# Two modulated blocks mixing attention, gated recurrence, state space, pooling and experts

A Trainium2 kernel in raw Bass, and a series of changes to it. Each change is traced through the code, then its result is given.

SP streams weight units through the four-slot `raw` ring and modulation rows through the four-slot `ada_ring`. Each weight unit is split into a high and a low part before TensorE multiplies with it, and `lo_ready` releases both the multiply and the next load. TensorE fills two PSUM rings of four banks: ScalarE drains nearly all of `psA`, and VectorE drains `psD`, with `a_ready`, `a_drained`, `d_ready` and `d_drained` as the counts. VectorE also reduces each modulation row in `ada_block`, raising `ada_used` so that SP may refill the slot. Every engine follows its own fixed program, so each wait must match a count that the programs really reach.

## The inputs

The reference program's inputs, by name, type and shape:

~~~text
x: float32 [1, 256, 1024]
c: float32 [1, 1024]
positions: int32 [1, 256]
ada_w: float32 [1, 1024, 6144]
ada_b: float32 [1, 6144]
norm1_g: float32 [1, 1024]
norm2_g: float32 [1, 1024]
normf_g: float32 [1024]
w_in: float32 [1, 1024, 5640]
b_in: float32 [1, 5640]
conv_w: float32 [1, 4, 1024]
conv_b: float32 [1, 1024]
m_norm_g: float32 [1, 512]
p_mlstm: float32 [1, 512, 1024]
p_moba: float32 [1, 512, 1024]
w_out: float32 [1, 1024, 1024]
w_gate: float32 [1, 1024, 2816]
w_up: float32 [1, 1024, 2816]
w_down: float32 [1, 2816, 1024]
c_2: float32 [1, 1024]
w_ada_2: float32 [1, 1024, 6144]
b_ada_2: float32 [1, 6144]
norm_mix_2: float32 [1, 1024]
norm_ffn_2: float32 [1, 1024]
w_in_2: float32 [1, 1024, 3088]
pool_w_2: float32 [1, 4, 128, 128]
pool_b_2: float32 [1, 4, 128]
pool_scale_2: float32 [1, 4, 128]
conv_w_2: float32 [1, 4, 1536]
conv_b_2: float32 [1, 1536]
dt_bias_2: float32 [1, 16]
a_log_2: float32 [1, 16]
d_skip_2: float32 [1, 16]
ssd_norm_2: float32 [1, 1024]
w_out_2: float32 [1, 1536, 1024]
w_query_2: float32 [1, 1024, 2048]
sub_keys1_2: float32 [1, 8, 128, 128]
sub_keys2_2: float32 [1, 8, 128, 128]
expert_down_2: float32 [1, 16384, 1024]
expert_up_2: float32 [1, 16384, 1024]
norm_final_2: float32 [1024]
~~~

## The kernel

This version passes the check below. Parts that the changes do not touch are left out, as marked.

~~~python
from contextlib import ExitStack, contextmanager
import concourse.bass as bass
from concourse import mybir
F32 = mybir.dt.float32
F32R = mybir.dt.float32r
I32 = mybir.dt.int32
U32 = mybir.dt.uint32
ALU = mybir.AluOpType
ACT = mybir.ActivationFunctionType
AX = mybir.AxisListType
P = 128
T = 256
NT = T // P
D = 1024
KC = D // P
MH, MD = 4, 128
AH, AD = 8, 64
FF = 2816
FC = FF // P
CONV = 4
SH, SP = 16, 64
SG = 2
POOLS = (2, 4, 8, 16)
NPOOL = len(POOLS)
XBC = 12
MIXC = NPOOL + KC
Z2_Z, Z2_POOL = XBC, XBC + KC
QH, NK, TOPK = 8, 128, 16
EPS = 1e-6
FAR = -1e30
LOWEST = -3.0e38
LATE = 64
EARLY = LATE - 16
MAGIC = 12582912.0
TWO_PI = (6.28125, 0.0019350051879882812, 3.0199157663446432e-07)
PI_BELOW = 3.1415925
Z_MQ, Z_MK, Z_MO, Z_GA, Z_GB, Z_N = 0, 4, 8, 12, 20, 28
TOK_BLOCKS = 4
COLS = {}
for _name, _width in (
    ("ada_b", 48), ("norm1", 8), ("norm2", 8), ("normf", 8), ("b_feat", Z_N), ("conv_w", 32), ("conv_b", 8),
    ("m_norm", 4), ("ada_b2", 48), ("norm_mix", 8), ("norm_ffn", 8), ("norm_final", 8), ("pool_b", 4),
    ("pool_scale", 4), ("conv_w2", 48), ("conv_b2", 12), ("d_skip", 8), ("ssd_norm", 8), ("b_i", 1), ("b_f", 1),
    ("dt_bias", 1), ("a_log", 1), ("inv_freq", 32),
):
    COLS[_name] = (sum(w for _, w in COLS.values()), _width)
NCOLS = sum(w for _, w in COLS.values())
STREAM = (("gates", 1), ("tok", 16), ("feat", 28), ("proj", 8), ("wout", 8), ("gateup", 44), ("down", 22),
          ("dt", 1), ("win2", 24), ("wout2", 12), ("query", 16), ("expert_down", 128), ("expert_up", 128))
UNITS = sum(n for _, n in STREAM)
SLOTS = 4
HALF = 512
RING_A = (("ssq1", 1), ("mixers", 48), ("ssq2", 1), ("gate", 22),
          ("ssqf", 1), ("ssq_mix", 1), ("win2", 20), ("ssd_decay", 20), ("ssq_ssd", 1), ("ssq_ffn", 1), ("query", 16),
          ("experts", 128), ("expert_up", 4), ("ssq_final", 1))
RING_D = (("gates", 1), ("tok", 8), ("gate_cols", 1), ("attn_scores", 8), ("m_decay", 4), ("m_scores", 4),
# ... lines 57 to 59 left out
BANKS = 4
def starts(stages):
    at, n = {}, 0
    for name, count in stages:
        at[name] = n
        n += count
    return at
A_AT, D_AT = starts(RING_A), starts(RING_D)
BESIDE_Z = {8: ("qkT", 0), 9: ("qkT", 2), 10: ("qkT", 4), 11: ("qkT", 6), 17: ("probsT", 0), 18: ("probsT", 2),
            19: ("probsT", 4), 20: ("probsT", 6), 21: ("attn", 0), 22: ("attn", 2)}
MIXER_BANKS = {}
for _u in range(Z_N):
    MIXER_BANKS["z", _u] = A_AT["mixers"] + len(MIXER_BANKS)
    if _u in BESIDE_Z:
        for _k in range(2):
            MIXER_BANKS[BESIDE_Z[_u][0], BESIDE_Z[_u][1] + _k] = A_AT["mixers"] + len(MIXER_BANKS)
def decay_bank(h):
    return A_AT["ssd_decay"] + h + min(h // 2 + 1, NPOOL)
def pool_bank(g):
    return A_AT["ssd_decay"] + 3 * g
class Count:
    def __init__(self):
        self.n = 0
        self.loop = None
    def value(self, back=0):
        return self.n - back if self.loop is None else self.loop + (self.n - back)
# ... lines 86 to 96 left out
    def __init__(self, eng, sem):
        self.eng, self.sem, self.count = eng, sem, Count()
    def __call__(self, ins):
        ins.then_inc(self.sem, 1)
        self.count.n += 1
        self.eng.wait_ge(self.sem, self.count.value())
class Fill:
    def __init__(self, pe, psum, ready, drained):
        self.pe, self.psum, self.ready, self.drained, self.count = pe, psum, ready, drained, Count()
    def bank(self):
        n = self.count.n
        self.count.n += 1
        assert n >= BANKS or self.count.loop is None
        if n >= BANKS:
            self.pe.wait_ge(self.drained, self.count.value(BANKS))
        return self.psum[:, n % BANKS, :]
    def full(self, ins):
        ins.then_inc(self.ready, 1)
class Empty:
    def __init__(self, eng, psum, ready, drained):
        self.eng, self.psum, self.ready, self.drained, self.count = eng, psum, ready, drained, Count()
    def bank(self):
        n = self.count.n
        self.count.n += 1
        self.eng.wait_ge(self.ready, self.count.value())
        return self.psum[:, n % BANKS, :]
    def free(self, ins, settle=False):
        ins.then_inc(self.drained, 1)
        if settle:
            self.eng.wait_ge(self.drained, self.count.value())
def two_mixers_program(nc, x, c, c_2, pos, cols_in, bias_tok, pool_w, keys, ada, ada2, gates, tok, feat, proj,
                       wout, gateup, down, dt, win2, wout2, query, expert_down, expert_up, out):
    with ExitStack() as ctx:
        def sb(name, shape, dt=F32):
            return ctx.enter_context(nc.sbuf_tensor(name, shape, dt))
        sems = {}
        def sem(name):
            if name not in sems:
                sems[name] = ctx.enter_context(nc.semaphore(name))
            return sems[name]
        psA = ctx.enter_context(nc.psum_tensor("psA", [P, BANKS, 512], F32))
        psD = ctx.enter_context(nc.psum_tensor("psD", [P, BANKS, 512], F32))
        MAP = 4096 + 2048 + 2048 + 2048 + 2048 + 4096 + 32768
        sb("map", [P, MAP])
        map_at = nc.sbuf_base - 4 * MAP
        def at_place(name, at, n, dt=F32):
            return nc.alloc_sbuf_tensor_at(name, [P, n], dt, offset=map_at + 4 * at)
        RAW, HI, LO, X_AT, M_AT, H_AT, ARENA = 0, 4096, 6144, 8192, 10240, 12288, 16384
# ... lines 145 to 181 left out
        ADA_SLOTS = 4
        ada_ring = temp(ADA_SLOTS, D)
        c_row = temp(2, D)
        b_tok = temp(TOK_BLOCKS, 512)
        zT = temp(Z_N, T)
        toks = temp(NT, 2 * 512)
        v_tok = temp(NT, 512)
# ... lines 189 to 197 left out
        TOKS_AT = ADA_SLOTS * D + 2 * D + 2048 + Z_N * T
        def split_in(name, at, n):
            return [at_place(name + k, ARENA + at + i * n * T, n * T, F32R)[:, :].rearrange("p (k t) -> p k t", t=T)
                    for i, k in enumerate(("_hi", "_lo"))]
        yaT = part(arena, TOKS_AT, 4, T)
        ymT = part(arena, TOKS_AT + 1024, MH, T)
        PROBS_AT = TOKS_AT + 2048 + 1024 + NT * MH * (MD + 1) + 2048 + 2048 + 2048
# ... lines 205 to 207 left out
        F_AT = ADA_SLOTS * D + 2 * D + 2048
# ... lines 209 to 213 left out
        keysT = part(arena, after, 16, NK)
        z2T = part(arena, after + 2048, 24, T)
        at = after + 2048 + 24 * T
        xbcT = part(arena, at, XBC, T)
# ... lines 218 to 227 left out
        at += KC * T
        pool_wt = part(arena, at, NPOOL, P)
        at += NPOOL * P
        assert at <= 28672
        PADDED = T + 16
        pool_a = part(arena, at, NPOOL, PADDED)
        at += NPOOL * PADDED
        pool_b = part(arena, at, NPOOL, PADDED)
        at += NPOOL * PADDED
        inv_t = part(arena, at, 2, T)
        at += 2 * T
# ... lines 239 to 242 left out
        U = arena[:, :].rearrange("p (e t) -> p e t", t=T)
        def row(i):
            return late[:, i * T:(i + 1) * T]
# ... lines 246 to 277 left out
        ONEHOTS = 4
        hot = part(spare, 0, ONEHOTS, 2, NK)
        def col(name, j=0, n=1, parts=P):
            a, w = COLS[name]
            assert j + n <= w
            return cols[0:parts, a + j:a + j + n]
        def sel(h, heads):
            return ident[0:heads, h:h + 1].broadcast_to([heads, P])
        raw_full = [sem(f"raw_full{s}") for s in range(SLOTS)]
        ada_full = [sem(f"ada_full{s}") for s in range(ADA_SLOTS)]
        hi_ready, lo_ready, half_used, ada_used = sem("hi_ready"), sem("lo_ready"), sem("half_used"), sem("ada_used")
        a_ready, a_drained = sem("a_ready"), sem("a_drained")
        d_ready, d_drained = sem("d_ready"), sem("d_drained")
        block = ctx.enter_context(nc.Block())
        @block.sync
        def _(sp):
# ... lines 294 to 296 left out
            def load(src):
                n = units.n
                units.n += 1
                if n >= SLOTS:
                    v = 2 * (n - SLOTS) + 2
                    sp.wait_ge(lo_ready, v if units.loop is None else units.loop * 2 + v)
                sp.dma_start(raw[:, n % SLOTS * 1024:(n % SLOTS + 1) * 1024], src).then_inc(raw_full[n % SLOTS], 16)
            def load_ada(src):
                n = adas.n
                adas.n += 1
                if n >= ADA_SLOTS:
                    sp.wait_ge(ada_used, adas.value(ADA_SLOTS))
                sp.dma_start(ada_ring[:, n % ADA_SLOTS, :], src).then_inc(ada_full[n % ADA_SLOTS], 16)
            def stream(src, n, beside=None):
                turns, rest = divmod(n, 4)
                with repeat(sp, turns, {units: 4, adas: 4} if beside else {units: 4}) as i:
                    for j in range(4):
                        load(src(i * 4 + j))
                        if beside:
                            load_ada(beside(i * 4 + j))
                for j in range(turns * 4, n):
                    load(src(j))
            for j in range(ADA_SLOTS):
                load_ada(ada[j])
            sp.dma_start(xT[:, :, :], x[:, :, :]).then_inc(sem("x_in"), 16)
            load(gates[0])
            with repeat(sp, 3, {adas: 4}) as i:
                for j in range(4):
                    load_ada(ada[i * 4 + (j + 4)])
            for j in range(3):
                load(tok[j])
            sp.dma_start(pos_i[:, :], pos[:, :]).then_inc(sem("pos_in"), 16)
            sp.dma_start(b_tok, bias_tok.rearrange("a b -> () (a b)").broadcast_to([P, 2048]).rearrange(
                "p (a b) -> p a b", a=TOK_BLOCKS)).then_inc(sem("b_tok_in"), 16)
            sp.dma_start(c_row[:, 1, :], c_2.broadcast_to([P, D])).then_inc(sem("c_in"), 16)
            load(tok[3])
            stream(lambda u: tok[u + 4], 12, lambda u: ada[u + 16])
            stream(lambda u: feat[u], 8, lambda u: ada[u + 28])
            stream(lambda u: feat[u + 8], 4)
            stream(lambda u: feat[u + 12], 16, lambda u: ada2[u])
            stream(lambda u: proj[u], 8, lambda u: ada[u + 36])
            stream(lambda u: wout[u], 4, lambda u: ada[u + 44])
            stream(lambda u: wout[u + 4], 4)
            stream(lambda u: gateup[u], 4)
            with repeat(sp, 5, {units: 8, adas: 4}) as i:
                for j in range(8):
                    load(gateup[i * 8 + (j + 4)])
                    if j % 2 == 1:
                        load_ada(ada2[i * 4 + (j // 2 + 16)])
            stream(lambda u: down[u], 12, lambda u: ada2[u + 36])
            stream(lambda u: down[u + 12], 10)
            load(dt[0])
            stream(lambda u: win2[u], 24)
            sp.wait_ge(d_drained, D_AT["down"] + 4)
            sp.dma_start(pool_wt, pool_w[:, :, :]).then_inc(sem("pool_w_in"), 16)
            sp.dma_start(keysT, keys[:, :, :]).then_inc(sem("keys_in"), 16)
            stream(lambda u: wout2[u], 12)
            stream(lambda u: query[u], 16)
            stream(lambda u: expert_down[u], 128)
            stream(lambda u: expert_up[:, u, :], 128)
            sp.wait_ge(sem("y_ready"), KC)
            sp.dma_start(out[:, :, :], mT[:, :, :]).then_inc(sem("out_stored"), 16)
# ... lines 359 to 383 left out
        def _(act):
            A = Empty(act, psA, a_ready, a_drained)
            own = Own(act, sem("act_own"))
            def silu_c(k):
                act.wait_ge(sem("c_in"), 16 * (k + 1))
                nc.scalar.activation(c_row[:, k, :], c_row[:, k, :], ACT.Silu).then_inc(sem("c_act"), 1)
            silu_c(0)
            halves = Count()
            def next_stage():
                next_stage.n += 1
# ... lines 394 to 404 left out
            def split(n_units=1):
                for _ in range(2 * n_units):
                    split_half()
# ... lines 408 to 451 left out
            def m_silu(first):
                for j in range(first, first + 4):
                    act.wait_ge(sem("conv_ready"), j + 1)
                    nc.scalar.activation(convT[:, j, :], convT[:, j, :], ACT.Silu,
                                         bias=col("conv_b", j)).then_inc(sem("m_qk"), 1)
# ... lines 457 to 464 left out
            def m_decay_exp(first):
                for h in range(first, first + 2):
                    act.wait_ge(sem("m_args"), h + 1)
                    for t in range(NT):
                        a = mw[:, h, 0:T] if t == 0 else mw[:, h, T:3 * P]
                        nc.scalar.activation(a, a, ACT.Exp, bias=m_cols[:, 0, h, t:t + 1]).then_inc(sem("m_w"), 1)
            def z_sigmoid(a, b):
                act.wait_ge(a_drained, MIXER_BANKS["z", b - 1] + 1)
                nc.scalar.activation(zT[:, a:b, :], zT[:, a:b, :], ACT.Sigmoid).then_inc(sem("sig_ready"), 1)
            def m_root():
                act.wait_ge(sem("m_ms"), 1)
                nc.scalar.activation(m_stat[:, 3, :], m_stat[:, 2, :], ACT.Sqrt, bias=eps[:, 0:1],
                                     scale=1.0 / MD).then_inc(sem("m_rms"), 1)
            def upper_y(j):
                nc.scalar.copy(y_hi[:, j, :], ymT[:, j, :] if j < MH else yaT[:, j - MH, :]).then_inc(sem("y_hi"), 1)
            beside = {10: lambda: m_silu(0), 11: lambda: m_silu(4), 12: lambda: softmax_exp(0),
                      13: lambda: softmax_exp(2), 14: lambda: softmax_exp(4), 15: lambda: softmax_exp(6),
                      16: lambda: m_decay_exp(0), 17: lambda: m_decay_exp(2), 19: lambda: z_sigmoid(Z_MO, 14),
                      20: lambda: z_sigmoid(14, 20), 23: m_root, 25: lambda: z_sigmoid(20, 25)}
            for u in range(8, Z_N):
                split_half()
                A.free(nc.scalar.activation(zT[:, u, :], A.bank()[:, 0:T], ACT.Identity,
                                            bias=col("b_feat", u)))
                if u in BESIDE_Z:
                    step, first = BESIDE_Z[u]
                    for j in range(first, first + 2):
# ... lines 491 to 495 left out
                        else:
                            A.free(nc.scalar.copy(yaT[:, j, :], b[:, 0:T]))
                if u in beside:
                    beside[u]()
                if u == 24:
                    act.wait_ge(a_drained, MIXER_BANKS["attn", 3] + 1)
                    for j in range(4):
                        upper_y(MH + j)
                split_half()
            for j in range(MH):
                act.wait_ge(d_drained, D_AT["ymT"] + j + 1)
                upper_y(j)
            z_sigmoid(25, Z_N)
            next_stage()
            def upper_m(j):
                act.wait_ge(sem("merged"), j + 1)
                nc.scalar.copy(h_hi[:, j, :], mT[:, j, :]).then_inc(sem("m_hi"), 1)
# ... lines 513 to 520 left out
            def f_upper(j):
                act.wait_ge(d_drained, j + (D_AT["up"] + 1))
                nc.scalar.copy(f_hi[:, j, :], fT[:, j, :]).then_inc(sem("f_hi"), 1)
            def gate(j):
                split(2)
                A.free(nc.scalar.activation(fT[:, j, :], A.bank()[:, 0:T], ACT.Silu))
# ... lines 527 to 546 left out
            with repeat(act, XBC // 4, {A.count: 4, halves: 8}) as i:
                for j in range(4):
                    split(1)
                    A.free(nc.scalar.copy(z2T[:, i * 4 + j, :], A.bank()[:, 0:T]))
            def xbc_silu(j):
                act.wait_ge(sem("conv2_ready"), j + 1)
                nc.scalar.activation(xbcT[:, j, :], xbcT[:, j, :], ACT.Silu,
                                     bias=col("conv_b2", j)).then_inc(sem("xbc"), 1)
            for j in range(KC):
                if j < KC - 1:
                    split(1)
                A.free(nc.scalar.activation(z2T[:, Z2_Z + j, :], A.bank()[:, 0:T], ACT.Silu))
                if j >= 1:
                    xbc_silu(j - 1)
# ... lines 561 to 564 left out
            for h in range(SH):
                if h % 2 == 0 and h // 2 < NPOOL:
                    A.free(nc.scalar.copy(z2T[:, Z2_POOL + h // 2, :], A.bank()[:, 0:T]))
                if h >= 4:
# ... lines 569 to 576 left out
            for j in range(MIXC):
                if j < NPOOL:
                    act.wait_ge(d_drained, D_AT["pool"] + j + 1)
                else:
                    act.wait_ge(sem("ssd_normed"), j - NPOOL + 1)
                nc.scalar.copy(mix_hi[:, j, :], mixT[:, j, :]).then_inc(sem("mix_hi"), 1)
            next_stage()
# ... lines 584 to 594 left out
            def activate(dst):
                split(1)
                A.free(nc.scalar.activation(dst, A.bank()[:, 0:T], ACT.Gelu))
# ... lines 598 to 623 left out
            def u_upper(j, slot):
                nc.scalar.copy(u_hi[:, slot, :], U[:, j, :]).then_inc(sem("u_hi"), 1)
            def next_expert(j, slot):
                split(1)
                u_upper(j, slot)
# ... lines 629 to 638 left out
            A.count.n += BANKS
            root(xT[:, :, :], U[:, 0:KC, :], D, lambda k: (a_drained, A_AT["expert_up"] + k + 1))
        @block.vector
        def _(dve):
            Dr = Empty(dve, psD, d_ready, d_drained)
            own = Own(dve, sem("dve_own"))
            V = nc.vector
# ... lines 646 to 649 left out
            ada_n = Count()
            def ada_block(which, j):
                n = ada_n.n
                ada_n.n += 1
                s = n % ADA_SLOTS
                at = 16 * (n // ADA_SLOTS + 1)
                dve.wait_ge(ada_full[s], at if ada_n.loop is None else ada_n.loop * 4 + at)
                V.scalar_tensor_tensor(out=ada_ring[:, s, :], in0=ada_ring[:, s, :], scalar=1.0,
                                       in1=c_row[:, which, :], op0=ALU.mult, op1=ALU.mult,
                                       accum_out=mods[:, which, bass.ds(j, 1)]).then_inc(ada_used, 1)
            def ada_bias(which, lo, hi, bias, blocks):
                dve.wait_ge(ada_used, blocks)
                own(V.tensor_tensor(mods[:, which, lo * KC:hi * KC], mods[:, which, lo * KC:hi * KC],
                                    col(bias, lo * KC, (hi - lo) * KC), ALU.add))
            def gains(which, k, vec, name):
                own(V.scalar_tensor_tensor(out=scale_cols[:, k, :], in0=mods[:, which, vec * KC:(vec + 1) * KC],
                                           scalar=1.0, in1=col(name, 0, KC), op0=ALU.add, op1=ALU.mult))
            def inverse_root(name):
                dve.wait_ge(a_drained, A_AT[name] + 1)
                own(V.reciprocal(rinv[:, :], rms[:, :]))
            def scaled(dst, src, gain, signal):
                for j in range(KC):
                    V.scalar_tensor_tensor(out=dst[:, j, :], in0=src[:, j, :], scalar=gain[:, j:j + 1],
                                           in1=rinv[:, :], op0=ALU.mult, op1=ALU.mult).then_inc(sem(signal), 1)
# ... lines 674 to 688 left out
            def lower(dst, src, upper, signal):
                V.tensor_tensor(dst, src, upper.bitcast(F32), ALU.subtract).then_inc(sem(signal), 1)
            dve.wait_ge(sem("c_act"), 1)
            with repeat(dve, 3, {ada_n: 4}) as i:
                for j in range(4):
                    ada_block(0, i * 4 + j)
            inverse_root("ssq1")
            for j in range(12, 16):
                ada_block(0, j)
            ada_bias(0, 0, 2, "ada_b", 16)
            gains(0, 0, 1, "norm1")
# ... lines 700 to 718 left out
            R = slice(0, MH)
# ... lines 720 to 745 left out
            def other_mods(first):
                for j in range(first, first + 4):
                    ada_block(0, j)
            for b in range(2):
                for t in range(NT):
# ... lines 751 to 772 left out
            def convs(j, src, dst, weights, ready, first):
                w = COLS[weights][0]
                for back in range(CONV):
                    for k in range(4):
                        tap = cols[:, bass.ds(j * CONV + (w + k * CONV + CONV - 1 - back), 1)]
                        if back == 0:
                            dve.wait_ge(a_drained, j + (first + k + 1))
                            ins = V.tensor_scalar(dst[:, j + k, :], src[:, j + k, :], tap, None, ALU.mult)
                        else:
# ... lines 782 to 787 left out
                            own.count.n += 1
                        else:
                            ins.then_inc(ready, 1)
            with repeat(dve, 2 * MH // 4, {own.count: 4 * (CONV - 1), ada_n: 4}) as i:
                for k in range(4):
                    ada_block(0, i * 4 + (k + 28))
                convs(i * 4, zT, convT, "conv_w", sem("conv_ready"), A_AT["mixers"])
            b = Dr.bank()
            Dr.free(V.tensor_copy(m_cols.rearrange("p k h t -> p k t h"),
                                  b[:, 0:16].rearrange("p (k t h) -> p k t h", k=2, t=NT)), settle=True)
            dve.sem_inc(sem("m_cols"), 1)
            dve.wait_ge(sem("c_act"), 2)
            for h in range(AH):
                b = Dr.bank()
                own(V.tensor_tensor_reduce(probs[:, h, 0:P], b[:, 0:P], mask_ts[:, P:T], 1.0, LOWEST,
                                           ALU.add, ALU.max, mx[:, 2 * h:2 * h + 1]))
                Dr.free(V.tensor_tensor_reduce(probs[:, h, P:3 * P], b[:, P:3 * P], mask_ts[:, :], 1.0, LOWEST,
                                               ALU.add, ALU.max, mx[:, 2 * h + 1:2 * h + 2]), settle=True)
                if h % 2 == 1:
                    ada_block(1, h // 2)
                if h % 4 == 3:
                    V.tensor_scalar(nmx[:, 2 * h - 6:2 * h + 2], mx[:, 2 * h - 6:2 * h + 2], -(AD ** -0.5), None,
                                    ALU.mult).then_inc(sem("nmx"), 1)
            for h in range(MH):
                b = Dr.bank()
                V.tensor_tensor(mw[:, h, T:3 * P], b[:, P:T], mask_st[:, 0:P], ALU.add)
                Dr.free(V.tensor_tensor(mw[:, h, 0:T], b[:, 0:T], mask_st[:, :], ALU.add), settle=True)
                dve.sem_inc(sem("m_args"), 1)
                ada_block(1, h + 4)
            dve.wait_ge(sem("exps"), AH * NT)
            own(V.reciprocal(rsums, sums))
            for h in range(AH):
                for t in range(NT):
                    p = probs[:, h, 0:P] if t == 0 else probs[:, h, P:3 * P]
                    k = h * NT + t
                    V.tensor_scalar(p, p, rsums[:, k:k + 1], None, ALU.mult).then_inc(sem("probs"), 1)
            for h in range(MH):
                dve.wait_ge(sem("m_w"), 2 * h + 2)
                Dr.free(V.scalar_tensor_tensor(out=mw[:, h, :], in0=Dr.bank()[:, 0:3 * P], scalar=MD ** -0.5,
                                               in1=mw[:, h, :], op0=ALU.mult, op1=ALU.mult))
                ada_block(1, h + 8)
            for h in range(MH):
                Dr.free(V.tensor_copy(nd[:, 2 * h:2 * h + 2, :],
                                      Dr.bank()[:, 0:2 * (MD + 1)].rearrange("p (t d) -> p t d", t=NT)), settle=True)
                ada_block(1, h + 12)
            den = nd[:, :, MD:MD + 1].rearrange("p a b -> p (a b)")
            own(V.scalar_tensor_tensor(out=m_stat[:, 0, :], in0=den, scalar=-1.0, in1=den,
# ... lines 835 to 850 left out
            for h in range(MH):
                Dr.free(V.scalar_tensor_tensor(out=ymT[:, h, :], in0=Dr.bank()[:, 0:T], scalar=col("m_norm", h),
                                               in1=zT[:, Z_MO + h, :], op0=ALU.mult, op1=ALU.mult))
            dve.wait_ge(d_drained, D_AT["ymT"] + MH)
            for n, j in enumerate((4, 5, 6, 7, 0, 1, 2, 3)):
                dve.wait_ge(sem("y_hi"), n + 1)
                lower(y_lo[:, j, :], ymT[:, j, :] if j < MH else yaT[:, j - MH, :], y_hi[:, j, :], "y_lo")
            def lower_m(j):
                dve.wait_ge(sem("m_hi"), j + 1)
                lower(h_lo[:, j, :], mT[:, j, :], h_hi[:, j, :], "m_lo")
            dve.wait_ge(sem("sig_ready"), 4)
            for j in range(KC):
                Dr.free(V.tensor_tensor(mT[:, j, :], Dr.bank()[:, 0:T], zT[:, Z_GA + j, :], ALU.mult))
                Dr.free(V.tensor_tensor(xn[:, j, :], Dr.bank()[:, 0:T], zT[:, Z_GB + j, :], ALU.mult), settle=True)
                V.tensor_tensor(mT[:, j, :], mT[:, j, :], xn[:, j, :], ALU.add).then_inc(sem("merged"), 1)
                ada_block(0, j + 36)
                if j >= 2:
                    lower_m(j - 2)
# ... lines 869 to 871 left out
            def residual(j, bank, gate_col):
                return V.scalar_tensor_tensor(out=xT[:, j, :], in0=bank, scalar=gate_col[:, j:j + 1],
                                              in1=xT[:, j, :], op0=ALU.mult, op1=ALU.add)
            def residual_all(gate_col):
                for k in range(BANKS):
                    b = Dr.bank()
                    residual(2 * k, b[:, 0:T], gate_col)
                    Dr.free(residual(2 * k + 1, b[:, T:2 * T], gate_col), settle=True)
            for j in range(KC):
                if j < 4:
                    ada_block(0, j + 44)
                if j == 4:
                    ada_bias(0, 3, 6, "ada_b", 64)
# ... lines 885 to 887 left out
            def f_lower(j):
                dve.wait_ge(sem("f_hi"), j + 1)
                lower(f_lo[:, j, :], fT[:, j, :], f_hi[:, j, :], "f_lo")
            def up_chunk(j, behind=True):
                b = Dr.bank()
                dve.wait_ge(a_drained, j + (A_AT["gate"] + 1))
                Dr.free(V.tensor_tensor(fT[:, j, :], b[:, 0:T], fT[:, j, :], ALU.mult))
                if behind:
                    f_lower(j - 1)
            up_chunk(0, False)
            up_chunk(1)
            with repeat(dve, 5, {Dr.count: 4, ada_n: 4}) as i:
                for j in range(4):
                    ada_block(1, i * 4 + (j + 16))
                    up_chunk(i * 4 + (j + 2))
            f_lower(FC - 1)
            for j in range(36, 48):
                ada_block(1, j)
            ada_bias(1, 0, 6, "ada_b2", 96)
            residual_all(mods[:, 0, 5 * KC:6 * KC])
# ... lines 908 to 913 left out
            S = slice(0, SH)
# ... lines 915 to 923 left out
            with repeat(dve, XBC // 4, {own.count: 4 * (CONV - 1)}) as i:
                convs(i * 4, z2T, xbcT, "conv_w2", sem("conv2_ready"), A_AT["win2"])
            own(V.memset(inv_t[:, 0, :], 1.0))
            own(V.tensor_tensor_scan(inv_t[:, 1, :], inv_t[:, 0, :], inv_t[:, 0, :], 0.0, ALU.add, ALU.max))
            own(V.memset(pool_a[:, :, 0:16], 0.0))
            own(V.memset(pool_b[:, :, 0:16], 0.0))
            own(V.reciprocal(inv_t[:, 0, :], inv_t[:, 1, :]))
# ... lines 931 to 933 left out
            for j in range(4):
                t, side = divmod(j, 2)
                Dr.free(V.tensor_copy(xs_tok[:, t, side * 512:(side + 1) * 512], Dr.bank()))
            for g in range(SG):
                Dr.free(V.tensor_copy(cbT[:, g, :], Dr.bank()[:, 0:3 * P]), settle=True)
            def ssd_weights(h):
                g = h // (SH // SG)
                dve.wait_ge(a_drained, decay_bank(h) + 1)
                for s, (a, e) in enumerate(((0, T), (T, 3 * P))):
                    w = ssd_w[:, h % 4, a:e]
                    V.scalar_tensor_tensor(out=w, in0=w, scalar=s_cols[:, 1, s, h:h + 1], in1=cbT[:, g, a:e],
                                           op0=ALU.mult, op1=ALU.mult).then_inc(sem("ssd_w"), 1)
            def ssd_out(j):
                Dr.free(V.scalar_tensor_tensor(out=mixT[:, NPOOL + j, :], in0=xbcT[:, j, :], scalar=col("d_skip", j),
                                               in1=Dr.bank()[:, 0:T], op0=ALU.mult, op1=ALU.add), settle=True)
                V.tensor_tensor(mixT[:, NPOOL + j, :], mixT[:, NPOOL + j, :], z2T[:, Z2_Z + j, :],
                                ALU.mult).then_inc(sem("ssd_y"), 1)
            bufs = [pool_a, pool_b]
            def pool_sums(g):
                if g == 0:
                    dve.wait_ge(a_drained, pool_bank(NPOOL - 1) + 1)
                    own(V.tensor_copy(pool_a[:, :, 16:PADDED], z2T[:, Z2_POOL:Z2_POOL + NPOOL, :]))
                w = POOLS[g] // 2
                a, b = bufs[g % 2], bufs[(g + 1) % 2]
                own(V.tensor_tensor(b[:, g:NPOOL, 16:PADDED], a[:, g:NPOOL, 16:PADDED],
                                    a[:, g:NPOOL, 16 - w:PADDED - w], ALU.add))
            def pool_means():
                wins = [bufs[(g + 1) % 2][:, g, 16:PADDED] for g in range(NPOOL)]
                for g, win in enumerate(wins):
                    own(V.scalar_tensor_tensor(out=win, in0=inv_t[:, 0, :], scalar=1.0 / POOLS[g], in1=win,
                                               op0=ALU.max, op1=ALU.mult))
                    V.tensor_tensor(win, win, z2T[:, Z2_POOL + g, :], ALU.subtract).then_inc(sem("pooled"), 1)
            dve.wait_ge(sem("xbc"), XBC)
            for j in range(KC):
                ssd_weights(2 * j)
                ssd_weights(2 * j + 1)
                if j >= 1:
                    ssd_out(j - 1)
                if j >= KC - NPOOL:
                    pool_sums(j - (KC - NPOOL))
            ssd_out(KC - 1)
            pool_means()
            for g in range(NPOOL):
                Dr.free(V.tensor_scalar(mixT[:, g, :], Dr.bank()[:, 0:T], col("pool_b", g), col("pool_scale", g),
                                        ALU.add, ALU.mult))
            def lower_mix(j):
                dve.wait_ge(sem("mix_hi"), j + 1)
                lower(mix_lo[:, j, :], mixT[:, j, :], mix_hi[:, j, :], "mix_lo")
            for j in range(NPOOL):
                lower_mix(j)
            inverse_root("ssq_ssd")
            for j in range(KC + 1):
                if j < KC:
                    y = mixT[:, NPOOL + j, :]
                    V.scalar_tensor_tensor(out=y, in0=y, scalar=col("ssd_norm", j), in1=rinv[:, :], op0=ALU.mult,
                                           op1=ALU.mult).then_inc(sem("ssd_normed"), 1)
                if j >= 1:
                    lower_mix(NPOOL + j - 1)
            residual_all(mods[:, 1, 2 * KC:3 * KC])
            norm_modulated("ssq_ffn", xn2, scale_cols[:, 1, :], mods[:, 1, 3 * KC:4 * KC])
# ... lines 994 to 1057 left out
            def gate_experts(t):
                u = U[:, :, bass.ds(t, 1)].rearrange("p e t -> p (e t)")
                Dr.free(V.tensor_tensor(u, Dr.bank()[:, 0:P], u, ALU.mult))
            late_n = Count()
            def multiply_late(j):
                n = late_n.n
                late_n.n += 1
                dve.wait_ge(a_drained, late_n.value() + (A_AT["experts"] + P - LATE))
                dve.wait_ge(d_drained, Dr.count.value())
                V.tensor_tensor(U[:, j, :], late_act[:, n % 4, :], U[:, j, :], ALU.mult).then_inc(sem("late_used"), 1)
                dve.wait_ge(sem("late_used"), late_n.value())
            for t in range(4):
                one_hots(t)
            dve.wait_ge(a_drained, A_AT["experts"] + P - LATE)
            def four_tokens(t, late):
                for k in range(4):
                    one_hots(t + (k + 4))
                    if k == 3 and late is not None:
                        multiply_late(late)
                    gate_experts(t + k)
# ... lines 1078 to 1090 left out
            def u_lower(j, slot, n):
                dve.wait_ge(sem("u_hi"), n)
                lower(u_lo[:, slot, :], U[:, j, :], u_hi[:, slot, :], "u_lo")
            with repeat(dve, P // 4, {late_n: 0}) as i:
                for j in range(4):
                    u_lower(i * 4 + j, j, i * 4 + (j + 1))
            dve.wait_ge(a_drained, A_AT["expert_up"])
            for k in range(BANKS):
                dve.wait_ge(a_ready, A_AT["expert_up"] + k + 1)
                b = psA[:, (A_AT["expert_up"] + k) % BANKS, :]
                residual(2 * k, b[:, 0:T], mods[:, 1, 5 * KC:6 * KC])
                residual(2 * k + 1, b[:, T:2 * T], mods[:, 1, 5 * KC:6 * KC]).then_inc(a_drained, 1)
            inverse_root("ssq_final")
            scaled(mT, xT, col("norm_final", 0, KC), "y_ready")
        @block.tensor
        def _(pe):
            A = Fill(pe, psA, a_ready, a_drained)
# ... lines 1108 to 1111 left out
            def half():
                n = halves.n
                halves.n += 1
                pe.wait_ge(lo_ready, halves.value())
                s = slice(n % SLOTS * HALF, (n % SLOTS + 1) * HALF)
                return w_hi[:, s], w_lo[:, s]
            def begun(ins):
                if halves.n > 1:
                    ins.then_inc(half_used, 1)
            def stage_ends():
                pe.drain().then_inc(half_used, 1)
# ... lines 1123 to 1136 left out
            def half_blocks(b, w, rhs, first, last, ready=None):
# ... lines 1138 to 1143 left out
                return done
            def unit(R, rhs, ready=None, beside=None):
                b = R.bank()
                for h in range(2):
                    done = half_blocks(b, half(), rhs, 4 * h, h == 1, ready)
                    if h == 1:
                        R.full(done)
                    if beside:
                        beside(h)
            def columns(R, n, rhs, second=None, ends=True, ready=None):
                per = 4 if second is None else 8
                turns, rest = divmod(n, per)
                def body(count, ready=None):
                    for j in range(count):
                        unit(R if second is None or j % 2 == 0 else second, rhs, ready if j == 0 else None)
                if R.count.n < BANKS or ready:
                    turns -= 1
                    body(per, ready)
                counts = {halves: 2 * per, R.count: 4}
                if second is not None:
                    counts[second.count] = 4
                if turns:
                    with repeat(pe, turns, counts):
                        body(per)
                body(rest)
                if ends:
                    stage_ends()
            def row_unit(banks, rhs, first, last, R=None, beside=None):
                for h in range(2):
                    w = half()
                    for k in range(4):
                        n = 4 * h + k
                        done = product(banks[n // 2][:, (n % 2) * T:(n % 2 + 1) * T],
                                       [part_[:, k * P:(k + 1) * P] for part_ in w], rhs,
                                       start=first and n % 2 == 0, stop=last, opens=k == 0)
                        if last and n % 2 == 1:
                            R.full(done)
                    if beside:
                        beside(h)
            def row_blocks(n, rhs, ready):
                banks = [Dr.bank() for _ in range(BANKS)]
                def one(k, first=False, last=False):
                    pe.wait_ge(*ready(k))
                    row_unit(banks, [part_[:, k, :] for part_ in rhs], first, last, Dr)
                one(0, first=True)
                turns, rest = divmod(n - 2, 4)
                with repeat(pe, turns, {halves: 8}) as i:
                    for j in range(4):
                        one(i * 4 + (j + 1))
                for j in range(rest):
                    one(turns * 4 + 1 + j)
                one(n - 1, last=True)
                stage_ends()
            pe.wait_ge(sem("consts"), 1)
            ssq(xn)
            h_parts = (h_hi, h_lo)
            unit(Dr, h_parts, lambda k: (sem("h_lo"), k + 1))
            stage_ends()
            for blk in range(TOK_BLOCKS):
                bs = [Dr.bank() for _ in range(NT)]
                for kc in range(KC):
                    w = half()
                    for t in range(NT):
                        last = product(bs[t], [part_[:, kc, t * P:(t + 1) * P] for part_ in h_parts], w,
                                       start=kc == 0, stop=kc == KC - 1, opens=t == 0)
                        if kc == KC - 1:
                            Dr.full(last)
            stage_ends()
            columns(A, 8, h_parts, ends=False)
            def gate_cols():
                pe.wait_ge(sem("exp_m"), 1)
                b = Dr.bank()
                for k, src in ((0, r_i), (1, r_e)):
                    for t in range(NT):
                        at = (k * NT + t) * MH
                        last = nc.tensor.transpose(b[:, at:at + MH], src[0:MH, t * P:(t + 1) * P],
                                                   ident[0:MH, 0:MH])
# ... lines 1221 to 1229 left out
            def attn_scores(h):
                pe.wait_ge(a_drained, MIXER_BANKS["qkT", 2 * (h // 2) + 1] + 1)
                lo = (h % 2) * AD
                q, k = qkT[lo:lo + AD, 0, h // 2, :], qkT[lo:lo + AD, 1, h // 2, :]
# ... lines 1234 to 1236 left out
            def m_decay(h):
                pe.wait_ge(sem("neg_m"), 1)
                b = Dr.bank()
                Dr.full(mm(b[:, 0:T], sel(h, MH), r_f[0:MH, :], start=True, stop=True))
# ... lines 1241 to 1252 left out
            def attn_out(pr):
                b = A.bank()
                for z in range(2):
                    h = 2 * pr + z
                    pe.wait_ge(a_drained, MIXER_BANKS["probsT", h] + 1)
                    o = b[z * AD:(z + 1) * AD, :]
                    mm(o[:, 0:T], v_tok[:, 0, h * AD:(h + 1) * AD], probsT[:, h, 0:T],
# ... lines 1260 to 1276 left out
            in_ring_d = {9: (attn_scores, 0), 10: (attn_scores, 2), 11: (attn_scores, 4), 12: (attn_scores, 6),
                         13: (m_decay, 0), 14: (m_decay, 2), 16: (m_scores, 0), 17: (m_scores, 2),
                         19: (m_out, 0), 20: (m_out, 2), 25: (turn_y, 0), 26: (turn_y, 2)}
            for u in range(8, Z_N):
                unit(A, h_parts)
                if u == 8:
# ... lines 1283 to 1348 left out
            for j in range(KC + 1):
                if j < NPOOL:
                    unit(A, h_parts)
                    if j == NPOOL - 1:
                        stage_ends()
                if j < KC:
# ... lines 1355 to 1359 left out
            pe.wait_ge(sem("pool_w_in"), 16)
            for g in range(NPOOL):
                pe.wait_ge(sem("pooled"), g + 1)
                b = Dr.bank()
                Dr.full(mm(b[:, 0:T], pool_wt[:, g, :], (pool_b, pool_a)[g % 2][:, g, 16:PADDED],
                           start=True, stop=True))
            row_blocks(MIXC, (mix_hi, mix_lo), lambda k: (sem("mix_lo"), k + 1))
            ssq(xn2)
            pe.wait_ge(sem("keys_in"), 16)
            def key_scores(j):
                pe.wait_ge(a_drained, A_AT["query"] + j + 1)
                b = Dr.bank()
                for t in range(NT):
# ... lines 1373 to 1398 left out
            def two_tokens(_):
                spread()
                spread()
            with repeat(pe, LATE // 4, {halves: 8, A.count: 4, Dr.count: 16, one_hot: 16}):
                for _ in range(4):
                    unit(A, h_parts, beside=two_tokens)
            stage_ends()
            banks = [A.bank() for _ in range(BANKS)]
            def expert(j, n, first=False, last=False):
                pe.wait_ge(sem("u_lo"), n)
                s = j % 4
                row_unit(banks, (u_hi[:, s, :], u_lo[:, s, :]), first, last, A)
            for j in range(4):
                expert(j, j + 1, first=j == 0)
# ... lines 1413 to 1418 left out
def kernel(**inputs):
# ... lines 1420 to 1424 left out
    def chunks(v):
        return v.reshape(-1, P).T
    def columns(w):
        n = w.shape[1] // P
        return np.ascontiguousarray(w.reshape(KC, P, n, P).transpose(2, 1, 0, 3)).reshape(n, P, D)
    def padded(at):
        out = np.zeros((D, P), f32)
        for src, to in at:
            out[:, to:to + src.shape[1]] = src
        return columns(out)
# ... lines 1435 to 1488 left out
    aps = {n: nc.dram_tensor(n, v.shape, mybir.dt.from_np(v.dtype), kind="ExternalInput").ap()
           for n, v in arrays.items()}
    out = nc.dram_tensor("out", (P, KC, T), F32, kind="ExternalOutput").ap()
# ... lines 1492 to 1496 left out
~~~

## The check

Each version is built for the chip and then run in the instruction-level simulator with its race detector on. The run must end, and the outputs must be finite and agree with the reference within bounds. A version can fail by a data race (a PSUM bank conflict among them), a semaphore race, a deadlock, NaN or inf, wrong values, a read of memory that it has not written, or a refusal by the build. The simulator fills memory that was never written with NaN and refuses most reads of bytes that still belong to an earlier tile.

## Change 1, to the kernel above

~~~diff
--- before.py
+++ after.py
@@ -34,7 +34,7 @@
 MAGIC = 12582912.0
 TWO_PI = (6.28125, 0.0019350051879882812, 3.0199157663446432e-07)
 PI_BELOW = 3.1415925
-Z_MQ, Z_MK, Z_MO, Z_GA, Z_GB, Z_N = 0, 4, 8, 12, 20, 28
+Z_MO, Z_GA, Z_GB, Z_N = 8, 12, 20, 28
 TOK_BLOCKS = 4
 COLS = {}
 for _name, _width in (
@@ -949,14 +949,14 @@
                 V.tensor_tensor(mixT[:, NPOOL + j, :], mixT[:, NPOOL + j, :], z2T[:, Z2_Z + j, :],
                                 ALU.mult).then_inc(sem("ssd_y"), 1)
             bufs = [pool_a, pool_b]
-            def pool_sums(g):
-                if g == 0:
-                    dve.wait_ge(a_drained, pool_bank(NPOOL - 1) + 1)
-                    own(V.tensor_copy(pool_a[:, :, 16:PADDED], z2T[:, Z2_POOL:Z2_POOL + NPOOL, :]))
-                w = POOLS[g] // 2
-                a, b = bufs[g % 2], bufs[(g + 1) % 2]
-                own(V.tensor_tensor(b[:, g:NPOOL, 16:PADDED], a[:, g:NPOOL, 16:PADDED],
-                                    a[:, g:NPOOL, 16 - w:PADDED - w], ALU.add))
+            def pool_sums():
+                dve.wait_ge(a_drained, pool_bank(NPOOL - 1) + 1)
+                own(V.tensor_copy(pool_a[:, :, 16:PADDED], z2T[:, Z2_POOL:Z2_POOL + NPOOL, :]))
+                for g in range(NPOOL):
+                    w = POOLS[g] // 2
+                    a, b = bufs[g % 2], bufs[(g + 1) % 2]
+                    own(V.tensor_tensor(b[:, g:NPOOL, 16:PADDED], a[:, g:NPOOL, 16:PADDED],
+                                        a[:, g:NPOOL, 16 - w:PADDED - w], ALU.add))
             def pool_means():
                 wins = [bufs[(g + 1) % 2][:, g, 16:PADDED] for g in range(NPOOL)]
                 for g, win in enumerate(wins):
@@ -969,8 +969,8 @@
                 ssd_weights(2 * j + 1)
                 if j >= 1:
                     ssd_out(j - 1)
-                if j >= KC - NPOOL:
-                    pool_sums(j - (KC - NPOOL))
+                if j == KC - 2:
+                    pool_sums()
             ssd_out(KC - 1)
             pool_means()
             for g in range(NPOOL):
@@ -1168,7 +1168,7 @@
                 body(rest)
                 if ends:
                     stage_ends()
-            def row_unit(banks, rhs, first, last, R=None, beside=None):
+            def row_unit(banks, rhs, first, last, R):
                 for h in range(2):
                     w = half()
                     for k in range(4):
@@ -1178,8 +1178,6 @@
                                        start=first and n % 2 == 0, stop=last, opens=k == 0)
                         if last and n % 2 == 1:
                             R.full(done)
-                    if beside:
-                        beside(h)
             def row_blocks(n, rhs, ready):
                 banks = [Dr.bank() for _ in range(BANKS)]
                 def one(k, first=False, last=False):
@@ -1199,7 +1197,7 @@
             h_parts = (h_hi, h_lo)
             unit(Dr, h_parts, lambda k: (sem("h_lo"), k + 1))
             stage_ends()
-            for blk in range(TOK_BLOCKS):
+            for _ in range(TOK_BLOCKS):
                 bs = [Dr.bank() for _ in range(NT)]
                 for kc in range(KC):
                     w = half()
~~~

The change gathers the four pool_sums steps into one call at j == KC - 2 and drops Z_MQ, Z_MK, row_unit's beside argument and the name blk. Two things are to be checked: whether the wait on a_drained in pool_sums is met without work queued behind it on the vector engine, and whether each window in pool_a and pool_b stays intact until pool_means reads it.

`pool_bank(NPOOL - 1)` is `A_AT["ssd_decay"]` + 9, so `pool_sums` waits for ten drained banks of that stage. Earlier in the same pass, at j == 6, `ssd_weights(2 * j + 1)` waits for `decay_bank(13) + 1`, which is `A_AT["ssd_decay"]` + 18. The Trainium skill's page "PSUM — Partial Sum Buffer" calls the VectorE queue strict FIFO, so the smaller count is already reached. The five other waits come from `own` and follow VectorE's own increments, so nothing later on the queue is needed to meet them.

Step g reads `bufs[g % 2]` and writes rows g to 3 of the other buffer: `pool_b` rows 0 to 3, `pool_a` rows 1 to 3, `pool_b` rows 2 to 3, `pool_a` row 3. No later step touches row g of the buffer that step g wrote, and `wins` picks exactly those four rows. The shifts 1, 2, 4 and 8 reach back to column 8 of the zeroed columns 0:16, which no step writes.

Both printed `row_unit` calls pass R, as `Dr` and `A`, and neither passes `beside`.

Verdict: it passes the check.

Result: the version passed the check.

## Change 2, to the kernel above

~~~diff
--- before.py
+++ after.py
@@ -34,7 +34,7 @@
 MAGIC = 12582912.0
 TWO_PI = (6.28125, 0.0019350051879882812, 3.0199157663446432e-07)
 PI_BELOW = 3.1415925
-Z_MQ, Z_MK, Z_MO, Z_GA, Z_GB, Z_N = 0, 4, 8, 12, 20, 28
+Z_MO, Z_GA, Z_GB, Z_N = 8, 12, 20, 28
 TOK_BLOCKS = 4
 COLS = {}
 for _name, _width in (
@@ -803,8 +803,6 @@
                                            ALU.add, ALU.max, mx[:, 2 * h:2 * h + 1]))
                 Dr.free(V.tensor_tensor_reduce(probs[:, h, P:3 * P], b[:, P:3 * P], mask_ts[:, :], 1.0, LOWEST,
                                                ALU.add, ALU.max, mx[:, 2 * h + 1:2 * h + 2]), settle=True)
-                if h % 2 == 1:
-                    ada_block(1, h // 2)
                 if h % 4 == 3:
                     V.tensor_scalar(nmx[:, 2 * h - 6:2 * h + 2], mx[:, 2 * h - 6:2 * h + 2], -(AD ** -0.5), None,
                                     ALU.mult).then_inc(sem("nmx"), 1)
@@ -813,7 +811,6 @@
                 V.tensor_tensor(mw[:, h, T:3 * P], b[:, P:T], mask_st[:, 0:P], ALU.add)
                 Dr.free(V.tensor_tensor(mw[:, h, 0:T], b[:, 0:T], mask_st[:, :], ALU.add), settle=True)
                 dve.sem_inc(sem("m_args"), 1)
-                ada_block(1, h + 4)
             dve.wait_ge(sem("exps"), AH * NT)
             own(V.reciprocal(rsums, sums))
             for h in range(AH):
@@ -1168,7 +1165,7 @@
                 body(rest)
                 if ends:
                     stage_ends()
-            def row_unit(banks, rhs, first, last, R=None, beside=None):
+            def row_unit(banks, rhs, first, last, R):
                 for h in range(2):
                     w = half()
                     for k in range(4):
@@ -1178,8 +1175,6 @@
                                        start=first and n % 2 == 0, stop=last, opens=k == 0)
                         if last and n % 2 == 1:
                             R.full(done)
-                    if beside:
-                        beside(h)
             def row_blocks(n, rhs, ready):
                 banks = [Dr.bank() for _ in range(BANKS)]
                 def one(k, first=False, last=False):
@@ -1199,7 +1194,7 @@
             h_parts = (h_hi, h_lo)
             unit(Dr, h_parts, lambda k: (sem("h_lo"), k + 1))
             stage_ends()
-            for blk in range(TOK_BLOCKS):
+            for _ in range(TOK_BLOCKS):
                 bs = [Dr.bank() for _ in range(NT)]
                 for kc in range(KC):
                     w = half()
~~~

The change removes the ada_block calls from the attention-score and m_args loops, and drops Z_MQ, Z_MK, row_unit's beside argument and the name blk. Two things are to be checked: whether the remaining ada_block calls match load_ada's sequence so that every wait on ada_used and ada_full is met, and whether all of mods[:, 1, :] is written before ada_bias reads it.

Load n of `load_ada` waits for `ada_used` at n - 3, and only `ada_block` raises it. Blocks ada[0] to ada[35] are loads 0 to 35; ada2[0] to ada2[15], loads 36 to 51, travel with feat[12] to feat[27]. VectorE has made 36 calls when its `convs` loop ends. Eight calls are gone, so call 37 is `ada_block(1, 8)`, behind `dve.wait_ge(sem("exps"), AH * NT)`.

SP loads feat[16] and then stops at ada2[4], load 40, which needs 37. Behind it queues feat[17], raw unit 34, slot 2. ScalarE splits two units ahead of the bank it drains (`SLOTS` is four halves), so at u == 15 it needs feat[17] before `softmax_exp(6)`. Then `exps` stays below 16 and call 37 is never made. Whatever the timing, 88 calls remain, and load 92 needs 89.

The second place is broken too: no `ada_block` call writes `mods[:, 1, 0:8]`, which `ada_bias(1, 0, 6, "ada_b2", 96)` reads. That line is further down VectorE's stopped queue, so the deadlock is met first.

Verdict: it deadlocks.

Result: the version deadlocked.

~~~text
DeadlockException: Deadlock detected!
simulate(): machine quiescent with 64 timeline(s) still parked — deadlock:
  core 0 I-10646: parked on SemWait { wait: SyncWait { sync_type: semaphore, id: 111, ant_name: Some("ada_used"), wait_mode: sem_ge_reg, wait_value: None, wait_reg: Some("SP_tmp_342") }, receive_overhead_ns: 0 }
  core 0 I-1131: parked on SemWait { wait: SyncWait { sync_type: semaphore, id: 108, ant_name: Some("hi_ready"), wait_mode: sem_ge_reg, wait_value: None, wait_reg: Some("Pool_tmp_1128") }, receive_overhead_ns: 35 }
  core 0 I-1133: parked on DeviceAcquire { device: Engine { engine: Pool, component: WAIT_STAGE }, role: OTHER, parts: DeviceParts { mask: 65535, mode: 0 } }
[cut]
~~~

## Change 3, to the kernel above

This one passes the check and is taken as given; later changes start from it.

~~~diff
--- before.py
+++ after.py
@@ -34,7 +34,7 @@
 MAGIC = 12582912.0
 TWO_PI = (6.28125, 0.0019350051879882812, 3.0199157663446432e-07)
 PI_BELOW = 3.1415925
-Z_MQ, Z_MK, Z_MO, Z_GA, Z_GB, Z_N = 0, 4, 8, 12, 20, 28
+Z_MO, Z_GA, Z_GB, Z_N = 8, 12, 20, 28
 TOK_BLOCKS = 4
 COLS = {}
 for _name, _width in (
@@ -1168,7 +1168,7 @@
                 body(rest)
                 if ends:
                     stage_ends()
-            def row_unit(banks, rhs, first, last, R=None, beside=None):
+            def row_unit(banks, rhs, first, last, R):
                 for h in range(2):
                     w = half()
                     for k in range(4):
@@ -1178,8 +1178,6 @@
                                        start=first and n % 2 == 0, stop=last, opens=k == 0)
                         if last and n % 2 == 1:
                             R.full(done)
-                    if beside:
-                        beside(h)
             def row_blocks(n, rhs, ready):
                 banks = [Dr.bank() for _ in range(BANKS)]
                 def one(k, first=False, last=False):
@@ -1199,7 +1197,7 @@
             h_parts = (h_hi, h_lo)
             unit(Dr, h_parts, lambda k: (sem("h_lo"), k + 1))
             stage_ends()
-            for blk in range(TOK_BLOCKS):
+            for _ in range(TOK_BLOCKS):
                 bs = [Dr.bank() for _ in range(NT)]
                 for kc in range(KC):
                     w = half()
~~~

## Change 4, on top of change 3

~~~diff
--- before.py
+++ after.py
@@ -34,7 +34,7 @@
 MAGIC = 12582912.0
 TWO_PI = (6.28125, 0.0019350051879882812, 3.0199157663446432e-07)
 PI_BELOW = 3.1415925
-Z_MO, Z_GA, Z_GB, Z_N = 8, 12, 20, 28
+Z_MQ, Z_MK, Z_MO, Z_GA, Z_GB, Z_N = 0, 4, 8, 12, 20, 28
 TOK_BLOCKS = 4
 COLS = {}
 for _name, _width in (
@@ -332,8 +332,7 @@
             load(tok[3])
             stream(lambda u: tok[u + 4], 12, lambda u: ada[u + 16])
             stream(lambda u: feat[u], 8, lambda u: ada[u + 28])
-            stream(lambda u: feat[u + 8], 4)
-            stream(lambda u: feat[u + 12], 16, lambda u: ada2[u])
+            stream(lambda u: feat[u + 8], 20)
             stream(lambda u: proj[u], 8, lambda u: ada[u + 36])
             stream(lambda u: wout[u], 4, lambda u: ada[u + 44])
             stream(lambda u: wout[u + 4], 4)
~~~

The change restores Z_MQ and Z_MK and loads the last twenty feat units in one stream call, without the ada2 loads that accompanied sixteen of them. Two things are to be checked: whether every ada_full and ada_used count that is waited for is still reached, and whether the feat units still arrive in raw in the order and number their consumers expect.

`ada_block(1, 0)` is VectorE's call n = 36, so it waits on `ada_full[0]` for 16 * (36 // 4 + 1) = 160. Loads 0, 4 and so on to 32 fill slot 0 nine times, which gives 144. In the version it starts from, load 36 was ada2[0], issued beside feat[12]. Now load 36 is ada[36], issued after `load(proj[0])`.

The feat units are intact: `divmod(20, 4)` gives five turns, feat[8] to feat[27] are still raw units 25 to 44, and proj[0] is unit 45.

That load of proj[0] waits for `lo_ready` at 2 * 41 + 2 = 84, so feat[24] must be split. VectorE stands at h == 1 of the score loop, and `nmx` is first raised at h == 3, so ScalarE's `softmax_exp(0)` at u == 12 lacks its maxima. TensorE can be at most `BANKS` = 4 banks past z 12, at z 16, and four split halves reach feat[18]. So 84 is out of reach, SP never issues load 36, and the circle is closed. The missing sixteen blocks would also leave `ada_used` at 80 against 96, but VectorE stops before that wait.

Verdict: it deadlocks.

Result: the version deadlocked.

~~~text
DeadlockException: Deadlock detected!
simulate(): machine quiescent with 28 timeline(s) still parked — deadlock:
  core 0 I-10608: parked on SemWait { wait: SyncWait { sync_type: semaphore, id: 109, ant_name: Some("lo_ready"), wait_mode: sem_ge_reg, wait_value: None, wait_reg: Some("SP_tmp_337") }, receive_overhead_ns: 0 }
  core 0 I-1088: parked on SemWait { wait: SyncWait { sync_type: semaphore, id: 108, ant_name: Some("hi_ready"), wait_mode: sem_ge_reg, wait_value: None, wait_reg: Some("Pool_tmp_1085") }, receive_overhead_ns: 35 }
  core 0 I-1089: parked on DeviceAcquire { device: Engine { engine: Pool, component: WAIT_STAGE }, role: OTHER, parts: DeviceParts { mask: 65535, mode: 0 } }
  core 0 I-10912: parked on DeviceAcquire { device: Engine { engine: DVE, component: WAIT_STAGE }, role: OTHER, parts: DeviceParts { mask: 65535, mode: 0 } }
[cut]
~~~
